# A change to a kernel

A Trainium2 kernel in raw Bass. Each change is traced through the code before it is run; then its result is given, and at the end why.

## The inputs

From the reference program:

~~~python
D_MODEL = 1024
BATCH = 1
SEQ = 256
DEPTH = 2
DEC_BATCH = 8
DEC_SEQ = 1
PAST_LEN = 2048
PAGE_SIZE = 128
MIX_WIDTH = D_MODEL
BRANCH = MIX_WIDTH // 4
S5_CH = 16
S5_GROUPS = BRANCH // S5_CH
S5_STATE = 64
HG_HEADS = 4
HG_DK = BRANCH // HG_HEADS
HG_DV = BRANCH // HG_HEADS
GLA_HEADS = 4
GLA_DK = BRANCH // (2 * GLA_HEADS)
GLA_DV = BRANCH // GLA_HEADS
GLA_LOWRANK = 16
GLA_TAU = 16.0
RET_HEADS = 4
RET_DK = BRANCH // (2 * RET_HEADS)
RET_DV = BRANCH // RET_HEADS
GATED_CHUNK = 16
RET_CHUNK = 64
ROPE_BASE = 10000.0
EPS = 1e-6
SPLIT_WIDTHS = (BRANCH, BRANCH,
                BRANCH, BRANCH, BRANCH, BRANCH,
                GLA_HEADS * GLA_DK, GLA_HEADS * GLA_DK, BRANCH, GLA_LOWRANK, BRANCH,
                RET_HEADS * RET_DK, RET_HEADS * RET_DK, BRANCH, BRANCH)
N_IN = sum(SPLIT_WIDTHS)
kernel_name = 'hybrid_s5_hgrn2_gla_retnet_step'
~~~

The reference program's inputs, by name, type and shape:

~~~text
x_prompt: float32 [1, 256, 1024]
x_sample: float32 [8, 1, 1024]
state_s5_re: float32 [2, 8, 16, 64]
state_s5_im: float32 [2, 8, 16, 64]
state_hgrn: float32 [2, 8, 4, 64, 64]
state_gla: float32 [2, 8, 4, 32, 64]
state_ret: float32 [2, 8, 4, 32, 64]
norm_w: float32 [2, 1024]
final_norm_w: float32 [1024]
w_in: float32 [2, 1024, 3088]
w_out: float32 [2, 1024, 1024]
s5_lam_re: float32 [2, 16, 64]
s5_lam_im: float32 [2, 16, 64]
s5_log_step: float32 [2, 16]
s5_b_re: float32 [2, 16, 64, 16]
s5_b_im: float32 [2, 16, 64, 16]
s5_c_re: float32 [2, 16, 16, 64]
s5_c_im: float32 [2, 16, 16, 64]
s5_d: float32 [2, 256]
s5_w_glu: float32 [2, 256, 256]
hgrn_lb_logits: float32 [2, 256]
hgrn_norm_w: float32 [2, 256]
gla_w_gate_up: float32 [2, 16, 128]
gla_b_gate: float32 [2, 128]
gla_norm_w: float32 [2, 256]
ret_norm_w: float32 [2, 256]
~~~

## The kernel

This version passes the check below. Parts that the changes do not touch are left out, as marked.

~~~python
from contextlib import ExitStack
import numpy as np
import concourse.bass as bass
from concourse import mybir
F32 = mybir.dt.float32
I32 = mybir.dt.int32
F32R = mybir.dt.float32r
ALU = mybir.AluOpType
ACT = mybir.ActivationFunctionType
P = 128
DEPTH = 2
D = 1024
KT = D // P
TP = 256
NS = 8
TT = TP + NS
NCH = 25
NZ = 8
NP = NCH - NZ
BL = 32
NB = TP // BL
NL = 5
SL = 4
SC = TP // SL
S5T = 8
NPW = SL + 1
# ... lines 27 to 38 left out
CHUNKS = [768, 896, 2048, 512, 640, 1536, 1664, 1024, 1152, 1792, 1920, 2320, 2448, 2576, 2704, 0, 128,
          256, 384, 1280, 1408, 2064, 2192, 2832, 2960]
# ... lines 41 to 50 stand in the diff
for _n, _w in _CW:
    CW[_n] = (_at, _at + _w)
# ... lines 53 to 55 left out
def constants():
    p = np.arange(P)
    t = {}
# ... lines 59 to 67 stand in the diff
    for i in p:
        if i % 32 < half:
            rot[i + half, i] = -1.0
# ... lines 71 to 79 stand in the diff
    t["gamma"] = np.exp(lg)[:, None]
    t["mult"] = np.tile(np.concatenate([np.arange(NPW), np.arange(SC)])[None, :], (P, 1))
# ... lines 82 to 94 left out
    for lev in range(NL):
# ... lines 96 to 99 left out
def build(nc, xt, w_in, w_out, par_d, s5m, w_glu, w_up, s5_in, hg_in, gla_in, ret_in, cst, msk,
          y_out, s5p_out, hgp_out, glap_out, retp_out, s5s_out, hgs_out, glas_out, rets_out):
    with ExitStack() as ctx:
        def sb(name, *shape, dt=F32):
            return ctx.enter_context(nc.sbuf_tensor(name, [P, *shape], dt))
        def sem(name):
            return ctx.enter_context(nc.semaphore(name))
# ... lines 107 to 110 left out
        zs = sb("zs", KT, TT)
        h = zs
        parm = sb("parm", Q_END)
# ... lines 114 to 121 stand in the diff
        eb = sb("eb", 3, TT)
# ... lines 123 to 127 left out
        r2 = ke[:, 0:2, :]
# ... lines 129 to 131 left out
        krt = kdr[:, TP:].rearrange("p (b c) -> p b c", b=2)
# ... lines 133 to 146 stand in the diff
        vt = tok[:, 0:12 * P].rearrange("p (b t c) -> p b t c", b=2, t=6)
        ket = tok[:, 12 * P:18 * P].rearrange("p (b t c) -> p b t c", b=2, t=3)
        s3 = sb("s3", 3, NB + 1, 64)
        retf = sb("retf", 64)
# ... lines 151 to 157 stand in the diff
        lbt = sb("lbt", 2, 4)
# ... lines 159 to 163 left out
        sinc, cosc = sb("sinc", S5T, SC), sb("cosc", S5T, SC)
# ... lines 165 to 174 left out
        bb_re, bb_im, bb_t = (lev[:, i * 1024:i * 1024 + 1024].rearrange("p (s j c) -> p s j c", s=S5T, j=SL) for i in range(3))
        ca_re = sb("ca_re", S5T, NPW, 32)
# ... lines 177 to 186 stand in the diff
        s5f = sb("s5f", 2, S5T)
        sv = [lev[:, 512 * i:512 * i + 512] for i in range(4)]
        NY = S5T * (NS + SC)
        yb, yt2 = lev[:, 3072:3072 + NY], lev[:, 3072 + NY:3072 + 2 * NY]
        yg = u
# ... lines 192 to 195 left out
        wk = ctx.enter_context(nc.psum_tensor("wk", [P, 5, 512], F32))
        def c(name):
            return cs[:, CW[name][0]:CW[name][1]]
        x_in = [sem(f"x_in{i}") for i in range(2)]
        par_in, small_in = sem("par_in"), sem("small_in")
        cst_in = [sem(f"cst_in{i}") for i in range(3)]
        w_in_sem = [sem(f"w_slot{i}") for i in range(RING)]
        wup_in, angles_ready = sem("wup_in"), sem("angles_ready")
        wg_in = sem("wg_in")
        s5m_in = [sem(f"s5m_in{i}") for i in range(DEPTH)]
        state_out = sem("state_out")
# ... lines 207 to 212 stand in the diff
        ms_done, proj_done, lrup_done, s5v_done, diag_done, lvl_done, tr_done, kv_done = (
            sem(n) for n in ("ms_done", "proj_done", "lrup_done", "s5v_done", "diag_done", "lvl_done", "tr_done", "kv_done"))
        rot_done, rsc_done, y_done, vb_done, o_done, rst_done, so_done, glu_done = (
            sem(n) for n in ("rot_done", "rsc_done", "y_done", "vb_done", "o_done", "rst_done", "so_done", "glu_done"))
        mean_done, var_done, out_done, gtr_done, kt_done = (
            sem(n) for n in ("mean_done", "var_done", "out_done", "gtr_done", "kt_done"))
        act_step, sq_ready, rstd_ready, chunk_evac, l_ready, k3_ready, eb_ready, lexp_ready, tr_evac = (
            sem(n) for n in ("act_step", "sq_ready", "rstd_ready", "chunk_evac", "l_ready", "k3_ready", "eb_ready", "lexp_ready", "tr_evac"))
        gtr_evac, sin_ready, y_evac, tanh_ready, glu_tanh, osq_ready, ors_ready, lb_act, lb2_act = (
            sem(n) for n in ("gtr_evac", "sin_ready", "y_evac", "tanh_ready", "glu_tanh", "osq_ready", "ors_ready", "lb_act", "lb2_act"))
        dve_step, h_ready, t_ready, ls_ready, b_ready, de_ready, ld_ready, ql_ready, att_ready, lvl_used = (
            sem(n) for n in ("dve_step", "h_ready", "t_ready", "ls_ready", "b_ready", "de_ready", "ld_ready", "ql_ready", "att_ready", "lvl_used"))
        lb_ready, ph_ready, tab_ready, tmat_ready, u_ready, s5v_used, s_ready, ke_ready, qv_ready = (
            sem(n) for n in ("lb_ready", "ph_ready", "tab_ready", "tmat_ready", "u_ready", "s5v_used", "s_ready", "ke_ready", "qv_ready"))
        s3_ready, rqm_ready, attr_ready, kvb_ready, ss_ready, tin_ready, yg_ready, qm_ready, vb_used, ym_ready = (
            sem(n) for n in ("s3_ready", "rqm_ready", "attr_ready", "kvb_ready", "ss_ready", "tin_ready", "yg_ready", "qm_ready", "vb_used", "ym_ready"))
        o_ready, mean_used, mix_ready, out_used, fin_ready, st_ready, lm_ready, zero_ready = (
            sem(n) for n in ("o_ready", "mean_used", "mix_ready", "out_used", "fin_ready", "st_ready", "lm_ready", "zero_ready"))
        pool_step, bb_ready, ca_ready, fs_ready, vd_ready, q4_ready, s5s_part, set_ready = (
            sem(n) for n in ("pool_step", "bb_ready", "ca_ready", "fs_ready", "vd_ready", "q4_ready", "s5s_part", "set_ready"))
        def chain(eng, steps):
            last = [None, {}]
            def step(ins, signal=None):
                s = signal if signal is not None else steps
                n = last[1].get(s.name, 0) + 1
                last[1][s.name] = n
                ins.then_inc(s, 1)
                last[0] = (s, n)
            def settle():
                eng.wait_ge(*last[0])
# ... lines 243 to 245 left out
        def qrt(ap, q):
            return ap[32 * q:32 * q + 32]
# ... lines 248 to 277 left out
        def ring_bank(layer, i):
            return pr[(layer * USES + i) % 3]
# ... lines 280 to 322 left out
        def _(pe):
            use = [0]
            def product(dst, done, operand_ready=None):
                for half in range(2):
# ... lines 327 to 329 left out
                    for n in range(KH):
# ... lines 331 to 333 left out
                        for p, (w, a) in enumerate(((w_hi, a_hi), (w_hi, a_lo), (w_lo, a_hi))):
                            mm = nc.tensor.matmul(dst, w[:, slot, n, :], a[:, k, :],
# ... lines 336 to 343 stand in the diff
                ring_free(pe, layer, i)
                product(ring_bank(layer, i)[:, 0:TT], proj_done,
                        (lambda k: part_ready(pe, 2 * layer, k)) if i == 0 else None)
            def low_rank(layer):
                pe.wait_ge(chunk_evac, layer * NCH + C_LR + 1)
# ... lines 349 to 352 left out
            def s5_turn(layer):
                pe.wait_ge(bb_ready, layer + 1)
                pe.wait_ge(attr_ready, layer + 1)
                for r in range(4):
                    for n in range(4):
                        src = (bb_re, bb_im)[r // 2][:, 4 * (r % 2) + n, :, :]
                        mm = nc.tensor.transpose(wk[:, r, P * n:P * n + P], src.rearrange("p j c -> p (j c)"), c("ident"))
# ... lines 360 to 428 stand in the diff
                    pe.wait_ge(tr_evac, layer * 6 + r)
                else:
                    if layer:
                        pe.wait_ge(o_ready, layer * 4)
                for n, t in enumerate(tiles):
                    mm = nc.tensor.transpose(wk[:, 4, P * n:P * n + P], t, c("ident"))
                mm.then_inc(tr_done, 1)
# ... lines 436 to 441 stand in the diff
                        rows = slice(32 * j, 32 * j + 32)
                        for hd in range(4):
                            t, hh = hd // 2, hd % 2
# ... lines 445 to 447 left out
                        for hd in range(4):
                            mm = nc.tensor.matmul(wk[32 * hd:32 * hd + 32, j, (3 * blk + 2) * 64:(3 * blk + 2) * 64 + 64],
# ... lines 450 to 452 left out
                mm.then_inc(kv_done, 1)
            def rotate(layer):
                pe.wait_ge(chunk_evac, layer * NCH + C_RK + 1)
                pe.wait_ge(lvl_used, layer * NL + 4)
                for n in range(2):
                    mm = nc.tensor.matmul(wk[:, 2 + n, 0:TT], c("rot"), r2[:, n, :], start=True, stop=True)
                mm.then_inc(rot_done, 1)
            def ret_scores(layer):
                pe.wait_ge(rqm_ready, layer + 1)
                pe.wait_ge(s3_ready, layer + 1)
                for hd in range(4):
                    rows = slice(64 * (hd // 2), 64 * (hd // 2) + 64)
                    nc.tensor.matmul(wk[:, hd, 0:TP], r2[rows, 1, 0:P], rqm[rows, hd % 2, 0:TP], start=True, stop=True)
                    mm = nc.tensor.matmul(wk[:, hd, TP:384], r2[rows, 1, P:TP], rqm[rows, hd % 2, P:TP], start=True, stop=True)
                mm.then_inc(rsc_done, 1)
            def sample_v(layer, n):
# ... lines 469 to 477 stand in the diff
                                              start=(t == 0), stop=(t == 1))
                mm.then_inc(vb_done, 1)
            def outputs(layer):
                pe.wait_ge(vb_used, layer + 1)
                pe.wait_ge(lvl_used, layer * NL + NL)
                pe.wait_ge(qm_ready, layer + 1)
                pe.wait_ge(tr_evac, layer * 6 + 6)
                for kind in range(2):
# ... lines 486 to 496 stand in the diff
                                q = qm[:, 4 * kind + 2 * t + hh, BL * b:BL * b + BL]
                                mm = nc.tensor.matmul(wk[rows, kind, TP * t + BL * b:TP * t + BL * b + BL], st, q,
                                                      start=False, stop=(t == 1 and b == NB - 1), skip_group_check=True)
                    mm.then_inc(o_done, 1)
                for t in range(2):
                    for hh in range(2):
                        rows = slice(64 * hh, 64 * hh + 64)
# ... lines 504 to 507 left out
                mm.then_inc(o_done, 1)
# ... lines 509 to 541 left out
                    nc.tensor.matmul(ring_bank(layer, i)[:, 0:TT], c("mean64"), o[:, 4 + t, :], start=True, stop=True)\
# ... lines 543 to 547 left out
                    nc.tensor.matmul(ring_bank(layer, i)[:, 0:TT], c("mean64"), osq[:, t, :], start=True, stop=True)\
# ... lines 549 to 555 left out
            for layer in range(DEPTH):
                mean_square(layer)
                for i in range(NCH):
# ... lines 559 to 566 stand in the diff
                        pe.wait_ge(ke_ready, layer + 1)
# ... lines 568 to 572 left out
                    if i == C_RK:
# ... lines 574 to 579 stand in the diff
                        pe.wait_ge(chunk_evac, layer * NCH + C_RV1 + 1)
# ... lines 581 to 584 left out
                    if i == NP:
# ... lines 586 to 593 stand in the diff
                    if i == NP + 5:
# ... lines 595 to 608 left out
        def _(act):
# ... lines 610 to 634 left out
            def split_weights(chunk):
                if chunk >= DEPTH * (NCH + KT):
                    return
                for j in (2 * chunk, 2 * chunk + 1):
                    act.wait_ge(w_in_sem[j % RING], 16 * (j // RING + 1))
                    half_used(act, j - WSLOTS)
                    step(fn(w_hi[:, j % WSLOTS, :, :], wring[:, j % RING, :, :], ACT.Copy), whi_ready)
            def split_operand(n):
                for k in range(KT):
# ... lines 644 to 647 left out
                    else:
                        act.wait_ge(mix_ready, n // 2 * KT + k + 1)
                        if k == 0:
                            act.wait_ge(proj_done, (n // 2 + 1) * NCH)
                    step(fn(a_hi[:, k, :], zs[:, k, :], ACT.Copy), ahi_ready)
            def evac(layer, i, dst):
                act.wait_ge(proj_done, layer * NCH + i + 1)
                m = dst.shape[0]
                step(fn(dst, ring_bank(layer, i)[0:m, 0:TT], ACT.Copy), chunk_evac)
                split_weights(layer * (NCH + KT) + i + 2)
# ... lines 658 to 663 stand in the diff
                settle()
                step(fn(lbt[:, :, 1], lbt[:, :, 1], ACT.Exp, scale=-1.0))
# ... lines 666 to 691 left out
            def decays(layer):
                act.wait_ge(b_ready, layer + 1)
                step(fn(eb[:, :, :], tl, ACT.Exp), eb_ready)
                act.wait_ge(de_ready, layer + 1)
# ... lines 696 to 702 stand in the diff
                step(fn(dst, wk[:, 4, 0:n] if len(dst.shape) == 2 else
                        wk[:, 4, 0:n].rearrange("p (a b) -> p a b", a=dst.shape[1]) if len(dst.shape) == 3 else
# ... lines 705 to 710 left out
            def silu(layer, i):
                act.wait_ge(proj_done, layer * NCH + i + 1)
# ... lines 713 to 719 left out
            for layer in range(DEPTH):
# ... lines 721 to 731 left out
                    use_logs()
# ... lines 733 to 742 stand in the diff
                level_exp(layer, 0)
# ... lines 744 to 791 left out
        def _(dve):
# ... lines 793 to 912 left out
            def s5_b(layer):
                L = slice(S5T * layer, S5T * layer + S5T)
# ... lines 915 to 928 left out
            def s5_within(layer):
# ... lines 930 to 933 left out
                step(nc.vector.memset(m4[:, :, 0:1], 0.0))
# ... lines 935 to 941 stand in the diff
                    step(stt(out=tmat[:, s, :], in0=c("rev"), scalar=par(Q_S5D + layer * S5T + s), in1=tmat[:, s, :],
                             op0=ALU.mult, op1=ALU.add), tmat_ready if s == S5T - 1 else None)
            def s5_relay(layer):
                dve.wait_ge(chunk_evac, layer * NCH + C_U1 + 1)
                if layer:
                    dve.wait_ge(y_done, layer * 2)
# ... lines 948 to 970 stand in the diff
                settle()
# ... lines 972 to 974 left out
                settle()
# ... lines 976 to 995 stand in the diff
                settle()
# ... lines 997 to 1010 left out
                step(tt(ke[:, :, 0:TP].rearrange("p a (b t) -> p a b t", t=BL),
                        bb[:, :, :, BL - 1:BL].to_broadcast([P, 3, NB, BL]), bb, ALU.subtract), de_ready)
# ... lines 1013 to 1020 stand in the diff
                step(tt(d[:, :, :, 0, :], mid, b[:, :, :, 0, :], ALU.subtract), ld_ready)
            def level_operands(layer, n):
# ... lines 1023 to 1063 stand in the diff
                    dve.wait_ge(stored, layer)
                dve.wait_ge(tr_evac, layer * 6 + 4)
# ... lines 1066 to 1107 left out
                step(tt(fl, fl, kvb, ALU.add), ss_ready)
            def gather_outputs(layer):
# ... lines 1110 to 1116 stand in the diff
                for hd in range(4):
                    step(cp(qrt(retf, hd), qrt(wk, hd)[:, 3, 64 * hd:64 * hd + 64]), st_ready if hd == 3 else None)
                dve.wait_ge(so_done, layer + 1)
                for hh in range(2):
                    rows = slice(64 * hh, 64 * hh + 64)
# ... lines 1122 to 1132 left out
            def s5_back(layer):
# ... lines 1134 to 1136 left out
                yv = yb.rearrange("p (t s k) -> p t s k", t=2, s=4)
# ... lines 1138 to 1145 stand in the diff
                step(stt(out=glu[:, :, :], in0=glu[:, :, :], scalar=1.0, in1=yg[:, :, :], op0=ALU.add, op1=ALU.mult))
# ... lines 1147 to 1161 left out
                lower_parts(2 * layer + 1)
# ... lines 1163 to 1175 stand in the diff
            s5_phases()
            for layer in range(DEPTH):
                scale_x(layer, Q_NORM + layer * KT, h_ready)
                if layer == 0:
                    lower_bounds()
                    dve.wait_ge(cst_in[1], 16)
                gate(layer)
# ... lines 1183 to 1193 stand in the diff
                step(tt(ke[:, :, 0:TP], ke[:, :, 0:TP], k3[:, :, 0:TP], ALU.mult), ke_ready)
# ... lines 1195 to 1213 stand in the diff
                s5_relay(layer)
# ... lines 1215 to 1223 left out
                s5_mix(layer)
# ... lines 1225 to 1230 stand in the diff
            step, settle = chain(pool, pool_step)
            tt, cp = nc.gpsimd.tensor_tensor, nc.gpsimd.tensor_copy
# ... lines 1233 to 1255 left out
            def s5_samples(layer):
                L = slice(S5T * layer, S5T * layer + S5T)
                a_r = are[:, L, 1:2].to_broadcast([P, S5T, NS])
                a_i = aim[:, L, 1:2].to_broadcast([P, S5T, NS])
                s_r, s_i = s5i[:, layer, 0, :, :], s5i[:, layer, 1, :, :]
                if layer == 0:
                    pool.wait_ge(small_in, 48)
                step(tt(s5t[:, 0, :, :], s_r, a_r, ALU.mult))
# ... lines 1264 to 1271 stand in the diff
            def split_weights(last):
                for j in range(split[0], 2 * min(last + 1, DEPTH * (NCH + KT))):
                    pool.wait_ge(whi_ready, j + 1)
                    half_used(pool, j - WSLOTS)
                    step(tt(w_lo[:, j % WSLOTS, :, :], wring[:, j % RING, :, :],
                            w_hi[:, j % WSLOTS, :, :].bitcast(F32), ALU.subtract), wlo_ready)
                    split[0] = j + 1
# ... lines 1279 to 1293 left out
            def sample_gates(layer):
                pool.wait_ge(eb_ready, layer * 2 + 1)
                pool.wait_ge(rqm_ready, layer + 1)
                pool.wait_ge(ss_in[layer], 48)
                step(cp(f4[:, 0:3, :], eb[:, :, TP:TT]))
# ... lines 1299 to 1314 stand in the diff
            split = [0]
            for layer in range(DEPTH):
# ... lines 1317 to 1321 left out
                if layer == 0:
                    for n in range(2):
                        pool.wait_ge(cst_in[n], 16)
# ... lines 1325 to 1367 left out
def layouts(d):
    f = {k: np.ascontiguousarray(a) for k, a in d.items()}
    L = DEPTH
# ... lines 1371 to 1384 left out
    heads = np.stack([f["hgrn_norm_w"].reshape(L, 2, P), f["gla_norm_w"].reshape(L, 2, P),
                      f["ret_norm_w"].reshape(L, 2, P)], 1)
    skip = np.tile(f["s5_d"].reshape(L, S5T, 1, 32), (1, 1, 4, 1))
    step = np.repeat(f["s5_log_step"][:, :, None], 64, 2)
# ... lines 1389 to 1407 left out
def kernel(**inputs):
# ... lines 1409 to 1417 left out
    L = DEPTH
# ... lines 1419 to 1429 left out
~~~

## The check

Each version is built for the chip and then run in the instruction-level simulator with its race detector on. The run must end, and the outputs must be finite and agree with the reference within bounds. A version can fail by a data race, a semaphore race, a deadlock, NaN or inf, wrong values, a read of memory that it has not written, or a refusal by the build. The simulator fills memory that was never written with NaN and refuses most reads of bytes that still belong to an earlier tile. The race detector takes semaphore waits and drains, with what follows from them, as order. Queue order serves between TensorE's matmuls and transposes, except in the row-tile case below; on another engine it does not order a compute instruction's write after an earlier compute instruction's read, whatever the distance. It also counts as data races, when nothing orders them, two engines on one PSUM bank and 32-partition quadrant, reads included; two matmuls from different row tiles of one tiling mode into one bank and quadrant; and two Pool instructions in which different Q7 cores both read or both write the same 16 partitions, the cores being counted from each operand's start partition. A wait on an engine's compute instruction covers its earlier compute instructions. Most reads of SBUF or PSUM bytes last written under another tensor's name are refused, padding included.

## Change 1, to the kernel above

~~~diff
--- before.py
+++ after.py
@@ -41,10 +41,10 @@
 (Q_NORM, Q_FINAL, Q_LOGIT, Q_GLAB, Q_HEADG, Q_S5D, Q_LR, Q_LI, Q_LS, Q_END) = np.cumsum(
     [0, DEPTH * KT, KT, DEPTH * 2, DEPTH, DEPTH * 6, DEPTH * S5T, DEPTH * S5T, DEPTH * S5T,
      DEPTH * S5T]).tolist()
-_CW = [("m64", 2), ("m32", 4), ("m2", 2), ("gamma", 1), ("mult", NPW + SC),
+_CW = [("m64", 2), ("m32", 4), ("m32q", 4), ("m2", 2), ("gamma", 1), ("mult", NPW + SC),
        ("reset", 3 * TT), ("ident", P), ("rot", P),
        ("cos", TT), ("sin", TT), ("kdec", TP), ("decay", 4 * TP),
-       ("mean64", P), ("ones64", P), ("sel_a", P), ("sel_b", P), ("rev", P), ("eye64", 64)]
+       ("pair", P), ("sel_a", P), ("sel_b", P), ("mean64", P), ("rev", P), ("eye64", 64)]
 CST_PARTS = ("m64", "reset", "cos")
 CW = {}
 _at = 0
@@ -59,9 +59,9 @@
     t["ident"] = np.eye(P)
     same64 = (p[:, None] // 64 == p[None, :] // 64)
     t["mean64"] = same64 / 64.0
-    t["ones64"] = same64 * 1.0
-    t["sel_a"] = (p[:, None] // 64 == p[None, :] // 32) * 1.0
-    t["sel_b"] = (p[:, None] // 64 + 2 == p[None, :] // 32) * 1.0
+    t["sel_a"] = (p[:, None] // 64 == p[None, :] // 32) / 64.0
+    t["sel_b"] = (p[:, None] // 64 + 2 == p[None, :] // 32) / 64.0
+    t["pair"] = (p[:, None] // 32 % 2 == p[None, :] // 64) * 1.0
     t["rev"] = ((p[:, None] % 32 == p[None, :] % 32) & (3 - p[:, None] // 32 == p[None, :] // 32)) * 1.0
     half = 16
     rot = np.zeros((P, P))
@@ -71,9 +71,10 @@
         else:
             rot[i - half, i] = 1.0
     t["rot"] = rot
-    t["eye64"] = (p[:, None] % 64 == np.arange(64)[None, :]) * 1.0
+    t["eye64"] = (p[:, None] % 64 == np.arange(64)[None, :]) * 64.0
     t["m64"] = (p[:, None] // 64 == np.arange(2)[None, :]) * 1.0
     t["m32"] = (p[:, None] // 32 == np.arange(4)[None, :]) * 1.0
+    t["m32q"] = t["m32"] * 32 ** -0.5
     t["m2"] = ((p[:, None] // 32) % 2 == np.arange(2)[None, :]) * 1.0
     log_gamma = np.log1p(-np.exp2(-5.0 - np.arange(4)))
     lg = log_gamma[p // 32]
@@ -114,8 +115,8 @@
         cs = sb("cs", CN)
         masks = sb("masks", NL, 64, dt=I32)
         ones_d = sb("ones_d", P)
-        qraw = sb("qraw", TT)
-        qv = sb("qv", 4, TT)
+        qv = sb("qv", 8, TT)
+        q3, qk = zs[:, 0:3, :], zs[:, 3:6, :]
         gates = sb("gates", 6, TT)
         x3, tl = gates[:, 0:3, :], gates[:, 3:6, :]
         k3 = sb("k3", 3, TT)
@@ -133,14 +134,13 @@
         ptmp = kdr[:, 0:S5T // 4 * NPW * 32].rearrange("p (s n c) -> p s n c", s=S5T // 4, n=NPW)
         qm = sb("qm", 8, TP)
         rs = qm[:, :, :].rearrange("p a t -> p (a t)")[:, 0:6 * TT].rearrange("p (a t) -> p a t", a=6)
-        lev = sb("lev", 4224)
-        dl = [lev[:, 768 * i:768 * i + 768].rearrange("p (g t) -> p g t", g=3) for i in range(2)]
-        kl = [lev[:, 1536 + 768 * i:2304 + 768 * i].rearrange("p (g t) -> p g t", g=3) for i in range(2)]
-        ql = [lev[:, 3072 + 512 * i:3584 + 512 * i].rearrange("p (g t) -> p g t", g=4) for i in range(2)]
+        lev = sb("lev", 3 * 3 * TP + 2 * 8 * P)
+        dl = [lev[:, 768 * i:768 * i + 768].rearrange("p (g t) -> p g t", g=3) for i in range(3)]
+        ql = [lev[:, 2304 + 1024 * i:3328 + 1024 * i].rearrange("p (g t) -> p g t", g=8) for i in range(2)]
         kvb = lev[:, 0:2048]
         vd = lev[:, 2048:3072].rearrange("p (g n) -> p g n", g=2)
         osq = lev[:, 2048:2048 + 6 * TT].rearrange("p (g t) -> p g t", g=6)
-        att = sb("att", 2, 4, 2, P)
+        att = sb("att", 2, 8, P)
         attr = gates[:, :, :].rearrange("p a t -> p (a t)")[:, 0:4 * 384].rearrange("p (a t) -> p a t", a=4)
         rt1, rt2 = gates[:, 0:2, :], gates[:, 2:4, :]
         tok = sb("tok", 18 * P)
@@ -151,7 +151,6 @@
         ss = sb("ss", 4, NS, 64)
         f4 = sb("f4", 4, NS)
         k4 = sb("k4", 4, NS)
-        q4 = sb("q4", 4, NS)
         qs_hg = sb("qs_hg", 2, NS, 2)
         qs_gr = sb("qs_gr", 2, NS, 4)
         lbc = sb("lbc", 2, 2, 3)
@@ -177,10 +176,9 @@
         ca_im = sb("ca_im", S5T, NPW, 32)
         gtr = qm[:, :, :].rearrange("p a t -> p (a t)").rearrange("p (n s m) -> p n s m", n=2, s=S5T)
         tmat = sb("tmat", S5T, P)
-        ub = sb("ub", S5T, NS + SC)
-        us0 = sb("us0", S5T, NS)
-        sr = sb("sr", S5T, NS + SC + 1)
-        si = sb("si", S5T, NS + SC + 1)
+        ub = sb("ub", S5T, NS + SC + NS)
+        sr = sb("sr", S5T, SC + NS)
+        si = sb("si", S5T, SC + NS)
         s5i = sb("s5i", DEPTH, 2, S5T, NS)
         s5n = sb("s5n", 2, S5T, NS)
         s5t = sb("s5t", 4, S5T, NS)
@@ -207,6 +205,7 @@
         s5s_used, s5f_ready, r2_used = (sem(n) for n in ("s5s_used", "s5f_ready", "r2_used"))
         ss_in = [sem(f"ss_in{i}") for i in range(DEPTH)]
         out_sem = sem("out_sem")
+        sum_ready, diag_used = sem("sum_ready"), sem("diag_used")
         whi_ready, wlo_ready, half_done = sem("whi_ready"), sem("wlo_ready"), sem("half_done")
         ahi_ready, alo_pool, alo_dve = sem("ahi_ready"), sem("alo_pool"), sem("alo_dve")
         stored = sem("stored")
@@ -336,8 +335,12 @@
                                                   start=(k == 0 and p == 0), stop=(k == KT - 1 and p == 2))
                     mm.then_inc(done if half else half_done, 1)
             def mean_square(n):
+                if n:
+                    pe.wait_ge(sum_ready, n)
+                    nc.tensor.matmul(wk[:, 0, 0:TT], ones_d[:, :], h[:, 0, :], start=True, stop=True).then_inc(ms_done, 1)
+                    return
                 for k in range(KT):
-                    pe.wait_ge(sq_ready, n * KT + k + 1)
+                    pe.wait_ge(sq_ready, k + 1)
                     mm = nc.tensor.matmul(wk[:, 0, 0:TT], ones_d[:, :], h[:, k, :], start=(k == 0), stop=(k == KT - 1))
                 mm.then_inc(ms_done, 1)
             def project(layer, i):
@@ -360,69 +363,59 @@
                     mm.then_inc(gtr_done, 1)
             def s5_response(layer):
                 pe.wait_ge(ca_ready, layer + 1)
-                pe.wait_ge(gtr_evac, layer * 4 + 4)
+                pe.wait_ge(tr_evac, layer * 6 + 6)
                 for s in range(S5T):
                     for n, (b, ca) in enumerate(((bb_re, ca_re), (bb_im, ca_im))):
-                        mm = nc.tensor.matmul(wk[0:32, 2 + s // 4, P * (s % 4):P * (s % 4) + P], b[:, s, 0, :],
+                        mm = nc.tensor.matmul(wk[32 * (s // 4):32 * (s // 4) + 32, 4, P * (s % 4):P * (s % 4) + P], b[:, s, 0, :],
                                               ca[:, s, 0:SL, :].rearrange("p j c -> p (j c)"),
                                               start=(n == 0), stop=(n == 1))
                 mm.then_inc(kt_done, 1)
             def s5_inputs(layer):
                 pe.wait_ge(u_ready, layer + 1)
-                pe.wait_ge(tr_evac, layer * 6 + 6)
+                pe.wait_ge(gtr_evac, layer * 4 + 4)
                 for n in range(2):
                     for s in range(S5T):
-                        nc.tensor.matmul(wk[:, n, SC * s:SC * s + SC], gtr[:, n, s, :], ub[:, s, NS:],
-                                         start=True, stop=True)
-                for n in range(2):
-                    for s in range(S5T):
-                        mm = nc.tensor.matmul(wk[:, 4, 64 * n + NS * s:64 * n + NS * s + NS], gtr[:, n, s, :], us0[:, s, :],
+                        a = (NS + SC) * (s % 4)
+                        mm = nc.tensor.matmul(wk[:, 2 * n + s // 4, a:a + NS + SC], gtr[:, n, s, :], ub[:, s, 0:NS + SC],
                                               start=True, stop=True)
                 mm.then_inc(s5v_done, 1)
             def s5_outputs(layer, n):
                 if n == 0:
                     pe.wait_ge(s_ready, layer + 1)
                 if n == 0:
-                    pe.wait_ge(s5s_used, layer + 1)
+                    pe.wait_ge(tmat_ready, layer + 1)
                 if n:
                     pe.wait_ge(y_evac, layer * 2 + 1)
                 for s in range(4 * n, 4 * n + 4):
                     dst = wk[:, 4, 72 * (s - 4 * n):72 * (s - 4 * n) + 72]
-                    nc.tensor.matmul(dst, tmat[:, s, :], ub[:, s, :], start=True, stop=False)
-                    nc.tensor.matmul(dst, ca_re[:, s, 1:NPW, :].rearrange("p j c -> p (j c)"), sr[:, s, 0:72],
+                    nc.tensor.matmul(dst, tmat[:, s, :], ub[:, s, NS:], start=True, stop=False)
+                    nc.tensor.matmul(dst, ca_re[:, s, 1:NPW, :].rearrange("p j c -> p (j c)"), sr[:, s, :],
                                      start=False, stop=False)
-                    mm = nc.tensor.matmul(dst, ca_im[:, s, 1:NPW, :].rearrange("p j c -> p (j c)"), si[:, s, 0:72],
+                    mm = nc.tensor.matmul(dst, ca_im[:, s, 1:NPW, :].rearrange("p j c -> p (j c)"), si[:, s, :],
                                           start=False, stop=True)
                 mm.then_inc(y_done, 1)
             def diagonal(layer):
                 pe.wait_ge(qv_ready, layer + 1)
+                pe.wait_ge(lvl_used, layer * NL + NL)
                 if layer == 0:
-                    pe.wait_ge(cst_in[1], 16)
                     pe.wait_ge(cst_in[2], 16)
-                    pe.wait_ge(small_in, 48)
-                pe.wait_ge(k3_ready, layer + 1)
-                for blk in range(2):
-                    for g in range(2):
-                        rows = slice(64 * g, 64 * g + 64)
-                        for i in range(4):
-                            mm = nc.tensor.matmul(wk[:, 2 * blk + g, P * i:P * i + P],
-                                                  k3[rows, min(i, 2), P * blk:P * blk + P],
-                                                  qv[rows, i, P * blk:P * blk + P], start=True, stop=True)
+                for t in range(2):
+                    nc.tensor.matmul(wk[:, t, 0:TP], c("mean64"), qk[:, t, 0:TP], start=True, stop=True)
+                    mm = nc.tensor.matmul(wk[:, t, TP:2 * TP], c("pair")[64 * t:64 * t + 64, :], qk[64 * t:64 * t + 64, 2, 0:TP], start=True, stop=True)
                 mm.then_inc(diag_done, 1)
             def level(layer, n):
                 pe.wait_ge(ql_ready, layer * NL + n + 1)
-                if n < 2:
-                    pe.wait_ge(att_ready, layer * 4 + (2 if n == 0 else 4))
-                else:
+                if n >= 2:
                     pe.wait_ge(lvl_used, layer * NL + n - 1)
-                for g in range(2):
-                    rows = slice(64 * g, 64 * g + 64)
-                    for i in range(4):
-                        for blk in range(2):
-                            a = (2 * i + blk) * 64
-                            mm = nc.tensor.matmul(wk[:, 2 * (n % 2) + g, a:a + 64],
-                                                  kl[n % 2][rows, min(i, 2), P * blk:P * blk + P],
-                                                  ql[n % 2][rows, i, 64 * blk:64 * blk + 64], start=True, stop=True)
+                bank = 2 * (n % 2)
+                for blk in range(2):
+                    S, T = slice(P * blk, P * blk + P), slice(64 * blk, 64 * blk + 64)
+                    for t in range(2):
+                        a = P * (2 * t + blk)
+                        nc.tensor.matmul(wk[:, bank, a:a + P], dl[n % 3][:, t, S], ql[n % 2][:, 2 * t:2 * t + 2, T],
+                                         start=True, stop=True)
+                    mm = nc.tensor.matmul(wk[:, bank + 1, TP * blk:TP * blk + TP], dl[n % 3][:, 2, S], ql[n % 2][:, 4:8, T],
+                                          start=True, stop=True)
                 mm.then_inc(lvl_done, 1)
             def turn(layer, r, tiles):
                 if r:
@@ -436,6 +429,7 @@
             def block_states(layer):
                 pe.wait_ge(tr_evac, layer * 6 + 4)
                 pe.wait_ge(r2_used, layer + 1)
+                pe.wait_ge(diag_used, layer + 1)
                 pe.wait_ge(lvl_used, layer * NL + NL)
                 for blk in range(2):
                     for j in range(4):
@@ -469,9 +463,8 @@
                 pe.wait_ge(vd_ready, layer * 3 + n + 1)
                 if n == 0:
                     pe.wait_ge(s5v_used, layer + 1)
-                    pe.wait_ge(tmat_ready, layer + 1)
                     for t in range(2):
-                        mm = nc.tensor.matmul(wk[:, t, :], c("ones64"), vd[:, t, :], start=True, stop=True)
+                        mm = nc.tensor.matmul(wk[:, t, :], c("mean64"), vd[:, t, :], start=True, stop=True)
                 else:
                     for t in range(2):
                         mm = nc.tensor.matmul(wk[:, 1 + n, :], c(("sel_a", "sel_b")[t]), vd[:, t, :],
@@ -486,11 +479,11 @@
                     for t in range(2):
                         for hh in range(2):
                             rows = slice(64 * hh, 64 * hh + 64)
-                            g, i = (hh, t) if kind == 0 else (t, 2 + hh)
                             vtile = 2 * kind + t
                             for blk in range(2):
                                 nc.tensor.matmul(wk[rows, kind, TP * t + P * blk:TP * t + P * blk + P],
-                                                 vt[:, blk, vtile, rows], att[:, g, i, blk, :],
+                                                 vt[:, blk, vtile, rows],
+                                                 att[:, kind, 4 * t + 2 * blk + hh if kind == 0 else 4 * blk + 2 * t + hh, :],
                                                  start=(t == 0 and blk == 0), stop=False, skip_group_check=True)
                             for b in range(1, NB):
                                 st = s3[:, t if kind == 0 else 2, b, :]
@@ -559,8 +552,6 @@
                     project(layer, i)
                     if i == C_Q0:
                         low_rank(layer)
-                    if i == C_I0:
-                        diagonal(layer)
                     if C_I1 <= i < C_I1 + NL:
                         level(layer, i - C_I1)
                     if i == C_GV0:
@@ -574,6 +565,7 @@
                         turn(layer, 3, [v[:, 2 + t, P * b:P * b + P] for b in range(2) for t in range(2)])
                     if i == C_RV0:
                         rotate(layer)
+                        diagonal(layer)
                     if i == C_RV1:
                         block_states(layer)
                     if i == C_U0:
@@ -586,8 +578,8 @@
                         ret_scores(layer)
                     if i == NP + 1:
                         s5_turn(layer)
+                        s5_response(layer)
                     if i == NP + 2:
-                        s5_response(layer)
                         s5_inputs(layer)
                     if i == NP + 4:
                         sample_v(layer, 0)
@@ -658,6 +650,12 @@
             def sines(s, c):
                 step(fn(s[:, :, :], s[:, :, :], ACT.Sin, scale=TWO_PI))
                 step(fn(c[:, :, :], c[:, :, :], ACT.Sin, scale=TWO_PI), sin_ready)
+            def evac_heads(layer, i, t, heads, masks):
+                act.wait_ge(proj_done, layer * NCH + i + 1)
+                for n in range(heads.shape[1]):
+                    step(fn(heads[:, n, :], ring_bank(layer, i)[:, 0:TT], ACT.Copy, scale=c(masks)[:, n:n + 1]))
+                step(fn(q3[:, t, :], ring_bank(layer, i)[:, 0:TT], ACT.Copy, scale=64.0 if t < 2 else 32 ** -0.5), chunk_evac)
+                split_weights(layer * (NCH + KT) + i + 2)
             def lower_bounds():
                 act.wait_ge(lb_ready, 1)
                 step(fn(lbt[:, :, 1], lbt[:, :, 0], ACT.Abs))
@@ -696,7 +694,7 @@
                 step(fn(ke[:, :, 0:TP], ke[:, :, 0:TP], ACT.Exp), eb_ready)
             def level_exp(layer, n):
                 act.wait_ge(ld_ready, layer * NL + n + 1)
-                step(fn(dl[n % 2], dl[n % 2], ACT.Exp), lexp_ready)
+                step(fn(dl[n % 3], dl[n % 3], ACT.Exp), lexp_ready)
             def turned(layer, r, dst):
                 act.wait_ge(tr_done, layer * 6 + r + 1)
                 n = dst.free_size()
@@ -733,10 +731,10 @@
                 evac(layer, C_F0, x3[:, 0, :])
                 evac(layer, C_F1, x3[:, 1, :])
                 evac(layer, C_LR, lr_t[0:16, :])
-                evac(layer, C_Q0, qv[:, 0, :])
-                evac(layer, C_Q1, qv[:, 1, :])
+                evac_heads(layer, C_Q0, 0, qv[:, 0:2, :], "m64")
+                evac_heads(layer, C_Q1, 1, qv[:, 2:4, :], "m64")
                 gate_logs(layer)
-                evac(layer, C_GQ, qraw[:, :])
+                evac_heads(layer, C_GQ, 2, qv[:, 4:8, :], "m32q")
                 evac(layer, C_GK, k3[:, 2, :])
                 keys(layer)
                 decays(layer)
@@ -935,7 +933,7 @@
                 dve.wait_ge(kt_done, layer + 1)
                 for q in range(4):
                     for half in range(2):
-                        src = wk[0:32, 2 + half, :].rearrange("p (s m) -> p s m", s=4)[:, :, 0:32 * (q + 1)]
+                        src = wk[32 * half:32 * half + 32, 4, :].rearrange("p (s m) -> p s m", s=4)[:, :, 0:32 * (q + 1)]
                         step(cp(qrt(tmat, q)[:, 4 * half:4 * half + 4, 32 * (3 - q):P], src))
                 settle()
                 for s in range(S5T):
@@ -948,23 +946,31 @@
                 for a in range(4):
                     src = qrt(u, a)[:, :, 0:TP].rearrange("p t (k j) -> p t k j", j=SL)
                     for q in range(4):
-                        dst = qrt(ub, q)[:, :, NS:].rearrange("p (t s) k -> p t s k", t=2)[:, :, a, :]
+                        dst = qrt(ub, q)[:, :, NS:NS + SC].rearrange("p (t s) k -> p t s k", t=2)[:, :, a, :]
                         step(cp(dst, src[:, :, :, 3 - q]))
-                    for n, dst in enumerate((qrt(ub, 3)[:, :, 0:NS], qrt(us0, 0)[:, :, :])):
+                    for n, dst in enumerate((qrt(ub, 3)[:, :, NS + SC:], qrt(ub, 0)[:, :, 0:NS])):
                         step(cp(dst.rearrange("p (t s) k -> p t s k", t=2)[:, :, a, :], qrt(u, a)[:, :, TP:TT]),
                              u_ready if a == 3 and n == 1 else None)
             def s5_scan(layer):
                 co, sn = cosc[:, :, :], sinc[:, :, :]
-                vr, vi = (wk[:, n, :].rearrange("p (s k) -> p s k", s=S5T) for n in range(2))
+                inputs = [wk[:, 2 * n:2 * n + 2, 0:4 * (NS + SC)].rearrange("p a (s k) -> p a s k", s=4) for n in range(2)]
+                vr, vi = (z[:, :, :, NS:] for z in inputs)
                 t = [z.rearrange("p (s k) -> p s k", s=S5T) for z in sv]
+                t4 = [z.rearrange("p (a s k) -> p a s k", a=2, s=4) for z in sv]
+                co4, sn4 = (z[:, :, :].rearrange("p (a s) k -> p a s k", a=2) for z in (cosc, sinc))
                 dve.wait_ge(s5v_done, layer + 1)
                 dve.wait_ge(sin_ready, layer + 2)
                 if layer:
                     dve.wait_ge(stored, layer)
-                step(tt(t[0], vr, co, ALU.mult))
-                step(tt(t[1], vi, sn, ALU.mult))
-                step(tt(t[2], vi, co, ALU.mult))
-                step(tt(t[3], vr, sn, ALU.mult), s5v_used)
+                step(tt(t4[0], vr, co4, ALU.mult))
+                step(tt(t4[1], vi, sn4, ALU.mult))
+                step(tt(t4[2], vi, co4, ALU.mult))
+                step(tt(t4[3], vr, sn4, ALU.mult))
+                dve.wait_ge(s5s_part, layer + 1)
+                for n in range(2):
+                    step(tt(s5n[:, n, :, :].rearrange("p (a s) b -> p a s b", a=2),
+                            s5t[:, 2 * n, :, :].rearrange("p (a s) b -> p a s b", a=2),
+                            inputs[n][:, :, :, 0:NS], ALU.add), s5v_used if n else None)
                 settle()
                 step(tt(t[0], t[0], t[1], ALU.add))
                 step(tt(t[2], t[2], t[3], ALU.subtract))
@@ -976,20 +982,15 @@
                 step(tt(t[0], t[1], co, ALU.mult))
                 step(tt(t[2], t[3], sn, ALU.mult))
                 settle()
-                step(tt(sr[:, :, NS + 1:], t[0], t[2], ALU.subtract))
+                step(tt(sr[:, :, 1:SC], t[0][:, :, 0:SC - 1], t[2][:, :, 0:SC - 1], ALU.subtract))
+                step(tt(s5f[:, 0, :], t[0][:, :, SC - 1], t[2][:, :, SC - 1], ALU.subtract))
                 settle()
                 step(tt(t[0], t[1], sn, ALU.mult))
                 step(tt(t[2], t[3], co, ALU.mult))
-                dve.wait_ge(s5s_part, layer + 1)
-                for n in range(2):
-                    step(tt(s5n[:, n, :, :], s5t[:, 2 * n, :, :],
-                            wk[:, 4, 64 * n:64 * n + 64].rearrange("p (s b) -> p s b", s=S5T), ALU.add),
-                         s5s_used if n else None)
-                settle()
-                step(tt(si[:, :, NS + 1:], t[0], t[2], ALU.add), s_ready)
-                settle()
-                for n, s in enumerate((sr, si)):
-                    step(cp(s5f[:, n, :], s[:, :, NS + SC]), s5f_ready if n else None)
+                settle()
+                step(tt(si[:, :, 1:SC], t[0][:, :, 0:SC - 1], t[2][:, :, 0:SC - 1], ALU.add), s_ready)
+                step(tt(s5f[:, 1, :], t[0][:, :, SC - 1], t[2][:, :, SC - 1], ALU.add), s5f_ready)
+                settle()
             def gate(layer):
                 dve.wait_ge(l_ready, layer + 1)
                 step(stt(out=k3[:, 0:2, :], in0=x3[:, 0:2, :], scalar=0.0, in1=tl[:, 0:2, :], op0=ALU.max, op1=ALU.add), t_ready)
@@ -1013,8 +1014,10 @@
             def halves(ap, n):
                 return ap.rearrange("p g (n w h) -> p g n w h", w=2, h=1 << n)
             def level_diff(layer, n):
+                if n >= 3:
+                    dve.wait_ge(lvl_done, layer * NL + n - 2)
                 b = halves(tl[:, :, 0:TP], n)
-                d = halves(dl[n % 2], n)
+                d = halves(dl[n % 3], n)
                 hh = 1 << n
                 mid = b[:, :, :, 0, hh - 1:hh].to_broadcast([P, 3, TP // (2 * hh), hh])
                 step(tt(d[:, :, :, 1, :], b[:, :, :, 1, :], mid, ALU.subtract))
@@ -1023,41 +1026,34 @@
                 dve.wait_ge(lexp_ready, layer * NL + n + 1)
                 if n >= 2:
                     dve.wait_ge(lvl_done, layer * NL + n - 1)
-                d, kk = halves(dl[n % 2], n), halves(k3[:, :, 0:TP], n)
+                d, kk = halves(dl[n % 3], n), halves(k3[:, :, 0:TP], n)
                 qq = halves(qv[:, :, 0:TP], n)
                 dst = ql[n % 2].rearrange("p g (n h) -> p g n h", h=1 << n)
-                step(tt(halves(kl[n % 2], n)[:, :, :, 0, :], kk[:, :, :, 0, :], d[:, :, :, 0, :], ALU.mult))
-                step(tt(dst[:, 0:2], qq[:, 0:2, :, 1, :], d[:, 0:2, :, 1, :], ALU.mult))
-                step(tt(dst[:, 2:4], qq[:, 2:4, :, 1, :],
-                        d[:, 2:3, :, 1, :].to_broadcast([P, 2, TP >> (n + 1), 1 << n]), ALU.mult), ql_ready)
+                step(tt(d[:, :, :, 0, :], kk[:, :, :, 0, :], d[:, :, :, 0, :], ALU.mult))
+                for t, G in enumerate((slice(0, 2), slice(2, 4), slice(4, 8))):
+                    step(tt(dst[:, G], qq[:, G, :, 1, :],
+                            d[:, t:t + 1, :, 1, :].to_broadcast([P, G.stop - G.start, TP >> (n + 1), 1 << n]), ALU.mult),
+                         ql_ready if t == 2 else None)
             def level_scores(layer, n):
                 dve.wait_ge(lvl_done, layer * NL + n + 1)
                 settle()
                 for g in range(2):
-                    out = att[:, g].rearrange("p i b t -> p (i b) t")
-                    out = halves(out, n)[:, :, :, 1, :]
+                    out = halves(att[:, g], n)[:, :, :, 1, :]
                     data = wk[:, 2 * (n % 2) + g, :].rearrange("p (g n h) -> p g n h", g=8, h=1 << n)
                     mk = masks[:, n, :].rearrange("p (n h) -> p n h", h=1 << n).unsqueeze(1).to_broadcast([P, 8, 64 >> n, 1 << n])
                     step(nc.vector.copy_predicated(out, mk, data), lvl_used if g else None)
             def decayed_q(layer):
-                dve.wait_ge(eb_ready, layer * 2 + 1)
                 if layer:
                     dve.wait_ge(ors_ready, layer * 7)
-                for hh in range(2):
-                    step(stt(out=qm[:, hh:4:2, :], in0=eb[:, 0:2, 0:TP], scalar=c("m64")[:, hh:hh + 1], in1=qv[:, 0:2, 0:TP],
-                             op0=ALU.mult, op1=ALU.mult))
-                for hd in range(4):
-                    step(stt(out=qm[:, 4 + hd, :], in0=eb[:, 2, 0:TP], scalar=c("m32")[:, hd:hd + 1], in1=qv[:, 2 + hd % 2, 0:TP],
-                             op0=ALU.mult, op1=ALU.mult), qm_ready if hd == 3 else None)
-            def diagonal_scores(layer):
+                for t, G in enumerate((slice(0, 2), slice(2, 4), slice(4, 8))):
+                    step(tt(qm[:, G, :], qv[:, G, 0:TP], eb[:, t:t + 1, 0:TP].to_broadcast([P, G.stop - G.start, TP]), ALU.mult),
+                         qm_ready if t == 2 else None)
+            def diagonal(layer):
                 dve.wait_ge(diag_done, layer + 1)
-                if layer:
-                    dve.wait_ge(o_done, layer * 3)
-                for blk in range(2):
-                    for g in range(2):
-                        step(tt(att[:, g, :, blk, :], wk[:, 2 * blk + g, :].rearrange("p (i t) -> p i t", i=4),
-                                c("ident").unsqueeze(1).to_broadcast([P, 4, P]), ALU.mult), att_ready)
-                settle()
+                dve.wait_ge(tr_evac, layer * 6 + 4)
+                for kind in range(2):
+                    dst = v[:, 2 * kind:2 * kind + 2, 0:TP]
+                    step(tt(dst, dst, wk[:, 0:2, TP * kind:TP * kind + TP], ALU.mult), diag_used if kind else None)
             def carry(layer):
                 dve.wait_ge(kv_done, layer + 1)
                 if layer:
@@ -1110,7 +1106,8 @@
                 dve.wait_ge(vd_ready, layer * 3 + 3)
                 for kind in range(3):
                     dve.wait_ge(o_done, layer * 3 + kind + 1)
-                    step(cp(o[:, 2 * kind:2 * kind + 2, 0:TP], wk[:, kind, :].rearrange("p (t n) -> p t n", t=2)), o_ready)
+                    dst, src = o[:, 2 * kind:2 * kind + 2, 0:TP], wk[:, kind, :].rearrange("p (t n) -> p t n", t=2)
+                    step(tt(dst, src, dst, ALU.add) if kind < 2 else cp(dst, src), o_ready)
                 dve.wait_ge(rst_done, layer + 1)
                 if layer:
                     dve.wait_ge(stored, layer)
@@ -1138,8 +1135,8 @@
                 for a in range(4):
                     for j in range(4):
                         dst = qrt(yg, a)[:, :, 0:TP].rearrange("p t (k j) -> p t k j", j=SL)[:, :, :, j]
-                        step(ts(dst, qrt(yv, j)[:, :, a, NS:], 0.5, None, ALU.mult))
-                    step(ts(qrt(yg, a)[:, :, TP:TT], qrt(yv, 0)[:, :, a, 0:NS], 0.5, None, ALU.mult),
+                        step(ts(dst, qrt(yv, j)[:, :, a, 0:SC], 0.5, None, ALU.mult))
+                    step(ts(qrt(yg, a)[:, :, TP:TT], qrt(yv, 0)[:, :, a, SC:], 0.5, None, ALU.mult),
                          yg_ready if a == 3 else None)
             def s5_mix(layer):
                 dve.wait_ge(glu_tanh, layer + 1)
@@ -1163,13 +1160,16 @@
             def residual(layer, m):
                 dve.wait_ge(out_done, layer * KT + m + 1)
                 step(tt(x[:, m, :], x[:, m, :], ring_bank(layer, NCH + 8 + m)[:, 0:TT], ALU.add), out_used)
+            def sum_squares(layer, m):
+                dve.wait_ge(sq_ready, (layer + 1) * KT + m + 1)
+                settle()
+                step(tt(h[:, 0, :], h[:, 0, :], h[:, m, :], ALU.add), sum_ready if m == KT - 1 else None)
             step(nc.vector.memset(ones_d[:, :], 1.0 / D), zero_ready)
-            step(nc.vector.memset(lev[:, :], 0.0))
             step(nc.vector.memset(ub[:, :, :], 0.0))
-            step(nc.vector.memset(us0[:, :, :], 0.0))
+            step(nc.vector.memset(att[:, :, :], 0.0))
             step(nc.vector.memset(tmat[:, :, :], 0.0))
-            step(nc.vector.memset(sr[:, :, NS:NS + 1], 0.0))
-            step(nc.vector.memset(si[:, :, NS:NS + 1], 0.0))
+            step(nc.vector.memset(sr[:, :, 0:1], 0.0))
+            step(nc.vector.memset(si[:, :, 0:1], 0.0))
             settle()
             dve.wait_ge(par_in, 16)
             dve.wait_ge(cst_in[0], 16)
@@ -1183,11 +1183,10 @@
                 level_diff(layer, 0)
                 if layer == 0:
                     s5_coefficients()
-                dve.wait_ge(chunk_evac, layer * NCH + C_GQ + 1)
-                for n in range(2):
-                    step(ts(qv[:, 2 + n, :], qraw[:, :], c("m2")[:, n:n + 1], 32 ** -0.5, ALU.mult, ALU.mult),
-                         qv_ready if n else None)
                 level_diff(layer, 1)
+                dve.wait_ge(k3_ready, layer + 1)
+                dve.wait_ge(chunk_evac, layer * NCH + C_GK + 1)
+                step(tt(qk[:, :, 0:TP], q3[:, :, 0:TP], k3[:, :, 0:TP], ALU.mult), qv_ready)
                 settle()
                 level_operands(layer, 0)
                 dve.wait_ge(eb_ready, layer * 2 + 2)
@@ -1195,19 +1194,18 @@
                 level_operands(layer, 1)
                 settle()
                 level_diff(layer, 2)
-                level_diff(layer, 3)
                 if layer == 0:
                     dve.wait_ge(small_in, 48)
                     dve.wait_ge(cst_in[2], 16)
-                diagonal_scores(layer)
                 for n in range(NL):
                     level_scores(layer, n)
                     if n + 2 < NL:
                         level_operands(layer, n + 2)
                         settle()
-                    if n == 0:
-                        level_diff(layer, 4)
+                    if n < 2:
+                        level_diff(layer, n + 3)
                 rotary(layer)
+                diagonal(layer)
                 s5_b(layer)
                 carry(layer)
                 s5_chunk_angles(layer)
@@ -1225,6 +1223,9 @@
                 head_mix(layer)
                 for m in range(KT):
                     residual(layer, m)
+                    if m > 1:
+                        sum_squares(layer, m - 1)
+                sum_squares(layer, KT - 1)
             scale_x(DEPTH, Q_FINAL, fin_ready)
         @block.gpsimd
         def _(pool):
@@ -1264,8 +1265,8 @@
                 step(tt(s5t[:, 1, :, :], s_i, a_i, ALU.mult))
                 step(tt(s5t[:, 2, :, :], s_r, a_i, ALU.mult))
                 step(tt(s5t[:, 3, :, :], s_i, a_r, ALU.mult))
-                step(cp(sr[:, :, 0:NS], s_r))
-                step(cp(si[:, :, 0:NS], s_i))
+                step(cp(sr[:, :, SC:], s_r))
+                step(cp(si[:, :, SC:], s_i))
                 settle()
                 step(tt(s5t[:, 0, :, :], s5t[:, 0, :, :], s5t[:, 1, :, :], ALU.subtract))
                 step(tt(s5t[:, 2, :, :], s5t[:, 2, :, :], s5t[:, 3, :, :], ALU.add), s5s_part)
@@ -1299,16 +1300,12 @@
                 step(cp(f4[:, 3, :], c("gamma").to_broadcast([P, NS])))
                 step(cp(k4[:, 0:3, :], k3[:, :, TP:TT]))
                 step(nc.gpsimd.tensor_scalar(k4[:, 3, :], r2[:, 1, TP:TT], 32 ** -0.5, None, ALU.mult))
-                step(cp(q4[:, 0:2, :], qv[:, 0:2, TP:TT]))
-                step(tt(q4[:, 2, :], qv[:, 2, TP:TT], qv[:, 3, TP:TT], ALU.add))
-                step(cp(q4[:, 3, :], r2[:, 0, TP:TT]))
-                settle()
                 for t in range(2):
-                    step(tt(qs_hg[:, t, :, :], q4[:, t, :].unsqueeze(2).to_broadcast([P, NS, 2]),
-                            c("m64").unsqueeze(1).to_broadcast([P, NS, 2]), ALU.mult))
-                for n in range(2):
-                    step(tt(qs_gr[:, n, :, :], q4[:, 2 + n, :].unsqueeze(2).to_broadcast([P, NS, 4]),
-                            c("m32").unsqueeze(1).to_broadcast([P, NS, 4]), ALU.mult), q4_ready if n else None)
+                    step(cp(qs_hg[:, t, :, :], qv[:, 2 * t:2 * t + 2, TP:TT].rearrange("p h b -> p b h")))
+                step(cp(qs_gr[:, 0, :, :], qv[:, 4:8, TP:TT].rearrange("p h b -> p b h")))
+                step(tt(qs_gr[:, 1, :, :], r2[:, 0, TP:TT].unsqueeze(2).to_broadcast([P, NS, 4]),
+                        c("m32").unsqueeze(1).to_broadcast([P, NS, 4]), ALU.mult), q4_ready)
+                settle()
             def decay_sample_state(layer, n):
                 step(tt(ss[:, n, :, :], ss[:, n, :, :], f4[:, n, :].unsqueeze(2).to_broadcast([P, NS, 64]), ALU.mult),
                      fs_ready if n == 3 else None)
~~~

### Trace

1. Hunks in order.
- Constants: `m32q`, `pair` added, `ones64` dropped; `sel_a`, `sel_b` divided by 64, `eye64` times 64.
- `qv` grows to 8 groups; `q3`, `qk` alias `zs[:, 0:3]`, `zs[:, 3:6]`.
- `lev` becomes 4352 wide, three `dl` slots, `kl` removed, `ql` 8 groups; `att` reshaped to [2, 8, 128].
- `q4`, `us0` removed; `ub` 80 wide, `sr`, `si` 72 wide.
- New semaphores `sum_ready`, `diag_used`.
- PE: `mean_square` uses one matmul for n>0; `s5_response` moves to bank 4; `s5_inputs` to banks 0 to 3; `s5_outputs` waits `tmat_ready`; `diagonal` and `level` rewritten; `block_states` waits `diag_used`; `sample_v` uses `mean64`; `att` indices; call order.
- ACT: `evac_heads` writes `qv` and `q3`; `dl[n % 3]`.
- DVE: S5 layouts, `level_diff` wait, keys multiplied into `dl` in place, new `qk` product, `diagonal` scales `v`, `gather_outputs` adds, `sum_squares`, memsets.
- - Pool: `sr`/`si` columns, `qs_hg` and `qs_gr[:, 0]` copied from `qv`.

2. What else lives in `zs` when `q3` is written? `h = zs`, and `split_operand` reads it on ACT: `fn(a_hi[:, k, :], zs[:, k, :], ACT.Copy)`. The lower parts read it too (`alo_pool`, `alo_dve`, `lower_parts`). `evac_heads(layer, C_Q0, ...)` waits `proj_done >= layer*NCH + C_Q0 + 1`. Projection 0 carries `part_ready(pe, 2*layer, k)` for each k, so its completion follows the making of all eight operand parts; the body of `part_ready` is left out. On that reading every read of `zs` precedes the write of `q3` through a semaphore chain. The `qk` write on DVE follows `chunk_evac >= C_GK + 1`, later still.

3. Are `q3` and `qk` overwritten before use? The next writers of `zs` are the `silu` evacuations of chunks NP to 24 (destination left out). `silu(layer, NP)` waits on projection 17. PE `diagonal` runs at `i == C_RV0`. In `CHUNKS`, index 11 and 12 are 2320 and 2448 (ret q, k), 13 and 14 the ret values, so C_RV0 = 13. Matmuls complete in program order per the Trainium skill, "TensorE: Matmul & The Clock Gate", so projection 17 finishing covers the reads of `qk`, and `qv_ready` before them covers the DVE read of `q3`. That holds.

4. PE `diagonal` and row tiles. For t = 0: `mean64` with K = 128 into `wk[:, 0, 0:256]`, then `pair[0:64]` with K = 64 into `wk[:, 0, 256:512]`. For t = 1: K = 128 into bank 1, then `pair[64:128]` into `wk[:, 1, 256:512]`. The two 64-row tiles use banks 0 and 1, so no bank holds two row tiles of one mode. The full-array matmul beside each is another tiling mode. Banks 0 and 1 were last read by `level_scores(4)`; `pe.wait_ge(lvl_used, layer*NL + NL)` closes it. `rotate` uses banks 2 and 3.

5. Deadlock around `diag_used`? DVE order: `level_scores(4)`, `rotary`, `diagonal`. PE: `rotate`, `diagonal` at 13, `block_states` at 14. DVE `diagonal` needs `diag_done` and `tr_evac >= 4`; turn 3 is issued before the `C_RV0` branch. No cycle is visible. DVE reads banks 0 and 1 while PE `block_states` waits `diag_used`.

6. Values of the diagonal. `q3` is scaled by 64 and `mean64` divides by 64: the head sum. For GLA, `pair[p, j] = (p//32 % 2 == j//64)`; rows 0:64 hold heads 0 and 1, mapped to output halves 0 and 1 of value tile 0. `v[:, 2:4] *= wk[:, 0:2, 256:512]` matches. `sel/64` and `mean64` meet `eye64*64`. `gather_outputs` adds into `o`, which is right only if `o` aliases `v`; that definition is left out.

7. PE `level` lost its `att_ready` waits. Level 0 writes banks 0 and 1, level 1 banks 2 and 3. Earlier reader in layer 0: ACT reads the mean square in bank 0, ahead of `rstd_ready`, `h_ready` and the projections. `low_rank` banks are left out, but its result feeds `gate`, then `ld_ready`, then `ql_ready`. Layer 1 follows `out_done`. Ordered by the chain.

8. The removed `memset(lev[:, :], 0.0)`. It zeroed the second halves of `kl`. Now the stationary operand is `dl[n % 3][:, t, S]`, both halves written by `level_diff` and then Exp. `ql` is fully written: 8 × 128. The second half holds exp(b − mid) with b falling, so at most 1, finite; `copy_predicated` masks those rows. Of the other `lev` users, `vd` at 2048:3072 and `kvb` at 0:2048 lie in `dl` and `ql[0]` (0:3328), written by then under the same name. `yt2` ends at 3072 + 2×576 = 4224, inside `ql[1]` (3328:4352). Nothing unwritten remains.

9. `dl` slots. n = 3 uses slot 0, last read by PE level 0 and written by `level_operands(0)`; `wait_ge(lvl_done, layer*NL + 1)` covers both. n = 4 uses slot 1, wait 2. In `level_operands`, the first step writes half 0 of `d`, the others read half 1: disjoint. `ql[n % 2]` is guarded by `lvl_done >= n - 1`. Order on DVE: diff 3 after scores 0, operands 3 after scores 1, diff 4 after operands 3, operands 4 after scores 2. No cycle.

10. `att` is now zeroed once. Each layer rewrites the same masked entries, so the rest stays zero. The dropped `o_done` wait guarded layer 1's write after layer 0's PE reads; `gather_outputs` waited `o_done` on DVE already. Index check: bank group a/64 = 4t + 2blk + hh, and 4blk + head for GLA; `outputs` uses the same.

11. Dropped waits in PE `diagonal`: `cst_in[1]`, `small_in`, `k3_ready`. `ident` is first used by `turn`; DVE waits `cst_in[1]` before `gate`, which precedes `ke_ready`. `m64` on ACT needs `cst_in[0]`; DVE waits it before `h_ready`. `decayed_q` lost `eb_ready`; DVE waited `layer*2 + 2` earlier. Its `qv` comes through `chunk_evac`.

12. `evac_heads`: only the last step signals `chunk_evac`, and it covers the earlier ones. Layer 1's write of `qv` follows Pool's reads through `q4_ready`, `so_done` and `out_done`.

13. Bank 4. `s5_response` waits `tr_evac >= 6`. Outputs at partitions 0:32 and 32:64 are column tiles in different quadrants; groups are sequential, so a later `start` harms nothing. `s5_outputs(0)` overwrites bank 4 after `tmat_ready`, which follows the reads of `s5_within`. Turns 4 and 5 precede in PE order as far as printed; the lines above `i == NP` are partly left out.

14. `s5_inputs` writes banks 0 to 3, 288 columns each, after `gtr_evac` 4. `sample_v` waits `s5v_used`, now on the last read. In `s5_scan` each `tt` has one PSUM input and three free dims. `s5f` and `s5n` writes follow the `stored` wait at the head. `ub` layout: 0:8 first samples, 8:72 prompt, 72:80; `sr` column 0 zero, 1:64 shifted, 64:72 samples; `s5_back` reads `0:SC` and `SC:`. Consistent. `sample_v` lost `tmat_ready`, but banks 2 and 3 no longer hold the response.

15. `sum_squares(layer, m)` waits `sq_ready >= (layer+1)*8 + m + 1`, for m = 1 to 7, with `settle()` between adds. ACT squares m after `out_used` m (left out); DVE issues `residual(m+1)` first, so no cycle if that holds. PE waits `sum_ready >= n`. The later `scale_x` write follows `ms_done`.

16. Space per partition: `qv` +4224, `qraw` −1056, `lev` +512, constants +16, `ub`/`us0` even, `sr`/`si` −64, `q4` −128: about +3.5 KB; the total cannot be formed.

17. No printed line gives a certain fault. The riskiest new access is `q3` written over `zs`, closed by `act.wait_ge(proj_done, layer * NCH + i + 1)` behind `part_ready`. Residual risk lies in unseen bank use and the `o`/`v` alias. The forecast is a pass.

Verdict before the run: it passes the check (chance of passing: 60 in 100).

### Result

The version passed the check.

## Why change 1 passed

A near version failed with a data race:

~~~text
PsumBankConflict: PSUM bank conflict (core 0): PE WRITE(wk) and the earlier PE WRITE(wk) both use PSUM bank 4, partitions 0-31, and nothing orders them: the earlier instruction is PE instruction #393 and engine PE is only synchronized with PE instructions through #361. PSUM collision: two Tensor Engine matmuls from different row tiles (stationary operands at SBUF partitions 0 and 64, tiling mode 64x128) write the same PSUM bank quadrant (partitions 0-127 and 0-127) without ordering. The PE array runs different row tiles of one tiling mode concurrently; on trn2 this is NRT error 1004 (PSUM_COLLISION) at 4 or more fp32 columns per matmul and silently wrong sums at 1-2 columns.
[cut]
~~~

From that version to this one:

~~~diff
--- before.py
+++ after.py
@@ -401,7 +401,6 @@
                     pe.wait_ge(cst_in[2], 16)
                 for t in range(2):
-                    a = slice(TP * t, TP * t + TP)
-                    nc.tensor.matmul(wk[:, 0, a], c("mean64"), qk[:, t, 0:TP], start=True, stop=True)
-                    mm = nc.tensor.matmul(wk[:, 1, a], c("pair")[64 * t:64 * t + 64, :], qk[64 * t:64 * t + 64, 2, 0:TP], start=True, stop=True)
+                    nc.tensor.matmul(wk[:, t, 0:TP], c("mean64"), qk[:, t, 0:TP], start=True, stop=True)
+                    mm = nc.tensor.matmul(wk[:, t, TP:2 * TP], c("pair")[64 * t:64 * t + 64, :], qk[64 * t:64 * t + 64, 2, 0:TP], start=True, stop=True)
                 mm.then_inc(diag_done, 1)
             def level(layer, n):
@@ -1055,5 +1054,5 @@
                 for kind in range(2):
                     dst = v[:, 2 * kind:2 * kind + 2, 0:TP]
-                    step(tt(dst, dst, wk[:, kind, :].rearrange("p (t n) -> p t n", t=2), ALU.mult), diag_used if kind else None)
+                    step(tt(dst, dst, wk[:, 0:2, TP * kind:TP * kind + TP], ALU.mult), diag_used if kind else None)
             def carry(layer):
                 dve.wait_ge(kv_done, layer + 1)
~~~

The weakest place is PE `diagonal`. Its `pair` matmuls contract 64 partitions, `c("pair")[64 * t:64 * t + 64, :]`, so t = 0 and t = 1 are different row tiles, and no wait separates them. The check and the message both refuse two row tiles of one tiling mode writing one bank and quadrant unordered. The Trainium skill, "PSUM — Partial Sum Buffer", agrees that different row tiles must not access one bank together.

The near version sent both to `wk[:, 1, a]`, columns 0:256 and 256:512, all 128 partitions. Disjoint columns do not help. The message's stationary partitions 0 and 64 and mode 64x128 fit this pair. It names bank 4, not 1. `ring_bank` cycles over three banks of `pr`, so `wk` likely starts at bank 3; that allocation is not printed. The pairing does not rest on it: these are the only PE lines that differ from the version that passed, and the `mean64` matmuls beside them contract all 128 partitions.

This version writes `wk[:, t, TP:2 * TP]`: row tile 0 into `wk` bank 0, row tile 64 into bank 1. The DVE read `wk[:, 0:2, TP * kind:TP * kind + TP]` follows the new layout. The removed `diagonal` was safe the same way, through `wk[:, 2 * blk + g, ...]`. Each bank now also holds a 128-row `mean64` matmul; the check accepts that, and on the chip it is not run.

The trace in hindsight. The forecast was right. Step 4 decided it: the two 64-row tiles land in banks 0 and 1. Step 17 ranked `q3` over `zs` as riskiest; the near version failed at step 4's place instead.

Step 14 is false in "each `tt` has one PSUM input and three free dims": only six do, four `t4` products and two `s5n` adds; the later ones read SBUF only.

Steps 2, 3, 5, 6, 7, 13 and 15 rested on left-out lines: `part_ready`, the `silu` destination, C_RV0 = 13 inferred, turn order, the `o`/`v` alias, `low_rank` banks, ACT's squares. The pass settles those doubts and step 16's space total for the check, not for the chip.

To carry over. When a change adds matmuls whose stationary operands start at different partitions, such as 0 and 64, list the PSUM bank of each output. Row tiles of one tiling mode that write the same quadrant need separate banks, or a wait or an explicit drain between them, even at disjoint columns.
